# A change to a kernel

A Trainium2 kernel in raw Bass. Each change is traced through the code before it is run; then its result is given, and at the end why.

## The inputs

From the reference program:

~~~python
D_MODEL = 1024
BATCH = 1
SEQ = 256
DEPTH = 2
N_A = DEPTH // 2
N_B = DEPTH - N_A
HEAD_DIM = 64
N_MIX_HEADS = 12
N_KV_GROUPS = 2
HEADS_PER_GROUP = N_MIX_HEADS // N_KV_GROUPS
N_MEM_HEADS = 4
N_MEM = 256
L_CMP = 32
CMP_STRIDE = 16
CMP_HIDDEN = 256
L_SEL = 64
TOP_N = 16
WINDOW = 512
Q_BLOCK = 128
D_FF = 2816
CONV_WIDTH = 3
ROPE_THETA = 10000.0
EPS = 1e-6
NEG = -1e30
FORCE_BONUS = 1e4
MIX_W = N_MIX_HEADS * HEAD_DIM
MEM_W = N_MEM_HEADS * HEAD_DIM
BRANCH_KV_W = 6 * N_KV_GROUPS * HEAD_DIM
GATE_W = 3 * N_MIX_HEADS
A_IN = MIX_W + BRANCH_KV_W + GATE_W + MEM_W
B_IN = MIX_W + MEM_W
SHARED_W = 2 * MIX_W + N_MIX_HEADS
GRID_W = 64
CTX_LEN = 256
N_MIXERS = 3
NORM_EPS = 1e-6
N_MOD = 6
MLA_HEADS = 8
MLA_Q_LORA = 512
MLA_KV_LORA = 256
MLA_NOPE = 128
MLA_ROPE = 64
MLA_V = 128
CONV_DIM = D_MODEL
GQA_HEADS = 16
GQA_KV_HEADS = 8
GQA_HEAD_DIM = 128
MOE_GROUPS = 4
MOE_EXPERTS_PER_GROUP = 8
MOE_EXPERTS = MOE_GROUPS * MOE_EXPERTS_PER_GROUP
MOE_TOP_K = 2
MOE_FF = 512
def setup_inputs(seed=0):
    out = dict(first_inputs(seed))
    for name, value in second_inputs(seed + 1).items():
        if name != "x":
            out[name + "_2"] = value
    return out
def setup_inputs(seed=0):
    import zlib
    import numpy as np
    out = dict(_drawn_inputs(seed))
    spreads = {}
    factors = {'attn_norm': 3.7,
     'mem_norm': 8.0,
     'conv_b': 3.093,
     'a_gate_b': 8.0,
     'a_cmp_b1': 8.0,
     'a_cmp_b2': 4.691,
     'kv_norm': 3.705,
     'b_fgate': 32.208,
     'mla_g_q_2': 8.0,
     'mla_g_kv_2': 4.776,
     'moe_b_group_2': 20.368,
     'moe_b_expert_2': 10.257,
     'norm_ffn_g_2': 3.324}
    for name, (base, spread) in spreads.items():
        noise = np.random.default_rng([zlib.crc32(name.encode()), seed]).standard_normal(out[name].shape)
        drawn = base * np.exp(spread * noise) if base else spread * noise
        out[name] = __import__('jax').numpy.asarray(drawn.astype(out[name].dtype))
    for name, factor in factors.items():
        out[name] = (out[name] * factor).astype(out[name].dtype)
    return out
~~~

## The kernel

This version passes the check below. Parts that the changes do not touch are left out, as marked.

~~~python
from contextlib import ExitStack
import numpy as np
import concourse.bass as bass
from concourse import mybir
D = 1024
S = 256
L_CTX = 256
P = 128
KT = D // P
TC = S // P
EPS = 1e-6
DEPTH = 2
HD = 64
NH = 12
NG = 2
HPG = NH // NG
NM = 4
MIX_W = NH * HD
MEM_W = NM * HD
GATE_W = 3 * NH
KV0 = MIX_W
GATE0 = KV0 + 6 * NG * HD
QMEM0 = GATE0 + GATE_W
# ... lines 24 to 29 stand in the diff
TAPS = 3
SCALE_A = HD ** -0.5
NEG = -1e30
N_MOD = 6
QL, KVL = 512, 256
MH, NOPE, ROPE, VD = 8, 128, 64, 128
SCALE_M = (NOPE + ROPE) ** -0.5
GRID_W = 64
G, EPG = 4, 8
# ... lines 39 to 41 left out
ROWS = SLOTS * WIDE
FFK = FF // P
BPE = 3
CH = 4096
RING = 6
BANKS = 8
BW = 512
# ... lines 49 to 52 left out
ROUNDS = NB // WIDE
FAR = 4096.0
MOD_CHUNKS = N_MOD * D // BW
def stream_plan():
# ... lines 57 to 68 left out
    plan += [("mla_o", CH)] * 2
    plan += [("conv_in", KT * 384)] * KT + [("conv_out", CH)] * 2
# ... lines 71 to 77 stand in the diff
    return sum(PLAN[r][0] == name for r in RUN)
def width_of(name, i=0):
    return PLAN[RUN[first_of(name) + i]][1]
# ... lines 81 to 86 left out
def shape_constants():
# ... lines 88 to 91 left out
    s_, t_ = np.arange(P)[:, None], np.arange(P)[None, :]
# ... lines 93 to 96 left out
    half = HD // 2
# ... lines 98 to 101 left out
    end = (np.arange(N_CMP) * CMP_STRIDE + L_CMP - 1)
    rc = np.zeros((P, 2 * half), f)
    rc[:NG * N_CMP] = np.tile(cs[end].reshape(N_CMP, -1), (NG, 1))
# ... lines 105 to 112 left out
    ax = np.stack([np.cos(ang), np.sin(ang)], 1).astype(f)
    c["axial"] = ax.reshape(TC, P, 64).transpose(1, 0, 2).reshape(P, -1)
    q = np.zeros((P, 2), f)
# ... lines 116 to 122 stand in the diff
    r[:E, 0] = e[:, None] < e[None, :]
    r[:, 1] = WIDE * e // 2
    r[np.arange(E - 1), 2, e[1:]] = 1.0
# ... lines 126 to 136 left out
CONST_W = {"ident": P, "ones": P, "before": P, "causal": 2 * P, "axial": 128, "iota": P, "tokid": 4}
SMALL_W = {"gcols": KT * 7, "modg": KT * 4, "g_q": QL // P, "g_kv": KVL // P, "ccol": KT * 2, "conv3": KT * TAPS,
           "b_fgate": NH, "quarters": 2}
def two_blocks(nc, dram, out_x):
# ... lines 141 to 145 left out
    with ctx:
        def sb(name, shape, dt=fp32):
            return ctx.enter_context(nc.sbuf_tensor(name, shape, dt))
        WORK = 18944
        big = sb("big", [P, RING * CH + WORK])
        ring = big[:, 0:RING * CH].rearrange("p (r n) -> p r n", r=RING)
# ... lines 152 to 155 left out
        hT = sb("hT", [P, KT, 4 * P])
        const = {n: sb("c_" + n, [P, w]) for n, w in CONST_W.items()}
        small = {n: sb("s_" + n, [P, w]) for n, w in SMALL_W.items()}
# ... lines 159 to 167 left out
        ps = ctx.enter_context(nc.psum_tensor("ps", [P, BANKS, BW], fp32))
        y_rows = [nc.dram_tensor(f"y_rows{l}", [ROUNDS * ROWS, D], fp32, kind="Internal").ap() for l in range(DEPTH)]
        def area(lo, *shape, parts=P):
            n = int(np.prod(shape))
            assert lo + n <= WORK, (lo, shape)
            v = work[0:parts, lo:lo + n]
            names = "abcd"[:len(shape)]
            if len(shape) == 1:
                return v
            return v.rearrange(f"p ({' '.join(names)}) -> p {' '.join(names)}", **dict(zip(names, shape)))
# ... lines 178 to 189 left out
            def at(self, k):
                return k + self.base
# ... lines 192 to 194 left out
        const_loaded = ctx.enter_context(nc.semaphore("const_loaded"))
# ... lines 196 to 202 left out
        K = {n: Signal(n) for n in (
# ... lines 204 to 206 left out
            "ckv_turn_ready", "ckv_turned", "kpe_roped", "kpe_turn_ready", "kpe_turned", "qp_ready", "qp_copied_a",
# ... lines 208 to 214 stand in the diff
            "route_pe", "route_dve", "route_act", "y_fetched_0", "y_fetched_1", "hot_ready", "last_ready",
            "last_spread", "combined", "gate_diags", "gate_ready", "gate_copied", "zeros_ready", "rows_zeroed", "diag_done",
            "mod_landed_0", "mod_landed_1", "mod_used", "mod_ready", "mod_copied", "mod_summed", "mod_done")}
        chain = {"dve": 0, "act": 0}
        def link(v, ins):
            chain["dve"] += 1
            ins.then_inc(dve_step, 1)
            v.wait_ge(dve_step, chain["dve"])
# ... lines 223 to 226 left out
        def Stage(**counts):
            return {n: K[n].span(k) for n, k in counts.items()}
        def after(eng, *names):
            for name in names:
                for s in st[name].values():
                    if s.n:
                        eng.wait_ge(s.sem, s.end)
# ... lines 234 to 236 left out
        PX = 14336
# ... lines 238 to 241 left out
        projA = area(0, TC, A_IN)
        gates = area(3656, TC, NH, 3)
# ... lines 244 to 250 stand in the diff
        ropeT = area(4624, TC, 2, 32)
        rope_cmp = area(4752, 2, 32)
        cmp_bias = area(4816, TC, N_CMP)
        cmp_seen = area(4846, TC, N_CMP)
        hid = area(4876, 2, 2, NG * N_CMP)
        kcN = area(4996, HD)
        kcT = area(5060, NG * N_CMP)
        vcN = area(5090, NG, HD)
        kvmem = area(5304, TC, 2 * MEM_W)
        headsT = area(6328, 56, P)
        B_Q, B_QM, B_KM, B_K, B_CK = 0, 12, 16, 20, 28
        F_QM, F_KM, F_Q, F_K = 0, 4, 8, 32
        QN_BANKS = (0, 1, 3, 4)
        HT_END = 6328 + 36 * P
# ... lines 265 to 271 stand in the diff
        projB = area(0, TC, NH + NM, AUG)
# ... lines 273 to 281 left out
        mod_rows = hT[:, 6:8, 2 * P:4 * P]
# ... lines 283 to 327 left out
        QW = CH // 4
# ... lines 329 to 334 left out
        diag2 = area(15136, KT, P)
# ... lines 336 to 339 left out
        RB = 3 * CH
        U_ = TC * G
        R_ = TC + U_
# ... lines 343 to 346 left out
        bias = area(RB + 752, R_, EPG)
# ... lines 348 to 453 left out
        MOD_RUN = [[(m, 0) for m in range(MOD_CHUNKS)] + [(m, 1) for m in range(4)], [(m, 0) for m in range(MOD_CHUNKS)]]
# ... lines 455 to 459 left out
        st = {}
        def norm_stage(name, T, width=D, same_rows=False):
            n, new = T * max(1, width // BW), int(not same_rows)
            st[name] = Stage(squares_done=T * new, squares_summed=T * new, rvar_done=new, rstd_done=new, rows_scaled=T,
                             banks_ready=n, dve_evac=n)
        def raw_stage(name, dve, act=0, stats=True, diag=0):
            n = int(stats)
            st[name] = Stage(squares_done=2 * TC * n, rvar_done=n, rstd_done=n, rstd_ready=n, turn_ready=2 * TC, turned_v=dve,
                             turned_a=act, diag_done=diag, scales_ready=diag, scales_copied=diag)
        def evac_stage(name, n):
            st[name] = Stage(banks_ready=n, act_evac=(n + 1) // 2, dve_evac=n // 2)
# ... lines 471 to 474 left out
        def ffn_stage(name, loads=1):
# ... lines 476 to 483 left out
        def expert_stages(T, tag):
            nb = ROUNDS
            st["ent" + tag] = Stage(squares_done=2 * T, rvar_done=T, rstd_done=T, rstd_ready=T, turn_ready=2 * T,
                                    turned_a=2 * T, zdiag_done=1, z_ready=2, z_copied=2)
# ... lines 488 to 497 left out
        st["zero"] = Stage(zeros_ready=1, rows_zeroed=16 * DEPTH)
        raw_stage("normA0", 2 * TC)
        evac_stage("projA", -(-A_IN // BW) * TC)
# ... lines 501 to 509 stand in the diff
        raw_stage("normF0", 2 * TC, diag=1)
        ffn_stage("ffn0")
# ... lines 512 to 543 left out
        def col(t, c, c0, n=2 * HD):
            return t[:, c, c0:c0 + n]
        def twice(a):
            return (a, a)
        mem_k = [col(kvmem, c, j * 2 * HD) for j in range(NM // 2) for c in range(TC)]
        HEADS_A = [col(projA, c, j * 2 * HD) for j in range(NH // 2) for c in range(TC)]
# ... lines 550 to 562 stand in the diff
            def at(i):
                w, c = i // T, i % T
                return t[:, c, lo[w]:lo[w] + widths[w]], ps[:, i % BANKS, 0:widths[w]], 1.0
# ... lines 566 to 568 left out
        def by_token(r, at):
            def scaled(i):
                dst, src, _ = at(i)
# ... lines 572 to 574 left out
            def at(i):
                n = rows[i]
                return (headsT[0:n, 4 * i:4 * i + 4, :], ps[0:n, i % BANKS, :].rearrange("p (a b) -> p a b", a=4),
                        -SCALE_A if i in scaled else 1.0)
# ... lines 579 to 598 left out
        def _(sp):
            for c in range(TC):
                sp.dma_start(x_res[:, c, :], dram["x"][c * P:(c + 1) * P, :]).then_inc(x_loaded[c], 16)
            def load(n):
                if MOE_AT[0] <= n < MOE_AT[0] + RING:
                    done = st["moe0"]["quarter_done"]
                    sp.wait_ge(done.sem, done.at(12 * (ROUNDS - 1) + 4 * (n % BPE + 1)))
                elif n >= RING:
                    sp.wait_ge(chunk_used, n - RING + 1)
# ... lines 608 to 613 stand in the diff
                if whole and n0 < RING:
                    for u in range(RING):
                        load(n0 + u)
                    n0, count, whole = n0 + RING, count - RING, whole - 1
                if whole:
                    with sp.Fori(0, whole) as i:
                        for u in range(RING):
                            sp.wait_ge(chunk_used, i * RING + (n0 + u - RING + 1))
                            sp.dma_start(ring[:, (n0 + u) % RING, 0:w],
                                         dram["dense"][bass.ds(i * RING + (n0 + u + ahead), 1), :, 0:w]
                                         .rearrange("a p n -> p (a n)")).then_inc(slot_full[(n0 + u) % RING], 16)
                for n in range(n0 + whole * RING, n0 + count):
                    load(n)
            def loads(*names):
                for name in names:
                    n0, count = first_of(name), count_of(name)
                    if count > 2 * RING:
                        load_run(n0, count)
                    else:
                        for n in range(n0, n0 + count):
                            load(n)
            def load_experts(layer, tag, room):
# ... lines 636 to 639 left out
                def put(kind, e, q, half):
                    lo = half * (CH // 2)
# ... lines 642 to 664 left out
                sp.wait_ge(st["ent" + tag]["squares_done"].sem, st["ent" + tag]["squares_done"].end)
# ... lines 666 to 677 left out
            for q in range(3):
                sp.sem_inc(slot_full[6 + q], 16)
            load(0)
            load(1)
# ... lines 682 to 688 stand in the diff
            load_experts(0, "0", "mla_o")
            loads("conv_in", "conv_out")
            load_experts(1, "1", "conv_o")
            f = st["final"]
            for c in range(TC):
                sp.wait_ge(f["rows_scaled"].sem, f["rows_scaled"].at(c + 1))
                sp.dma_start(out_x[c * P:(c + 1) * P, :], x_res[:, c, :]).then_inc(stored, 16)
            sp.wait_ge(stored, 16 * TC)
        @block.tensor
        def _(pe):
            owed = [0]
            def mm(out, lhsT, rhs, start, stop, done=None):
                ins = nc.tensor.matmul(out, lhsT, rhs, start=start, stop=stop)
                if done is not None:
                    ins.then_inc(done, 1)
                elif owed[0]:
                    ins.then_inc(chunk_used, owed[0])
                    owed[0] = 0
            def tr_upper(out, rows, done=None):
                k = rows.shape[0]
                mm(out, rows, const["ident"][0:k, 0:k], True, True, done)
            def tr(out, rows, done=None):
                k = rows.shape[0]
                ins = nc.tensor.transpose(out, rows, const["ident"][0:k, 0:k])
                if done is not None:
                    ins.then_inc(done, 1)
                elif owed[0]:
                    ins.then_inc(chunk_used, owed[0])
                    owed[0] = 0
            nxt = [0]
            def take():
                n = nxt[0]
                nxt[0] += 1
                pe.wait_ge(slot_full[n % RING], landed_at(n))
                return ring[:, n % RING, :]
            def used(chunks=1):
                assert not owed[0]
                owed[0] = chunks
# ... lines 727 to 731 left out
            def norm(name, T, width=D):
# ... lines 733 to 735 left out
                for c in range(T):
                    pe.wait_ge(s["rows_scaled"].sem, s["rows_scaled"].at(c + 1))
                    for h in range(per):
                        i = c * per + h
                        if i >= 4:
                            pe.wait_ge(s["dve_evac"].sem, s["dve_evac"].at(i - 3))
# ... lines 742 to 748 stand in the diff
                    w = take()[:, 0:kt * cols].rearrange("p (k n) -> p k n", k=kt)
                    for c in range(T):
                        bank_free(s, i)
                        for k in range(kt):
                            if ready is not None and i < T and k % 4 == 0:
                                ready(c, k // 4)
# ... lines 755 to 760 stand in the diff
                    tr(ps[:, bank, k * P:(k + 1) * P], rows(c)[:, (4 * h + k) * P:(4 * h + k + 1) * P],
# ... lines 762 to 764 left out
                nc.tensor.matmul(ps[:, bank, 0:n], const["ones"][:], d, start=True, stop=True)\
# ... lines 766 to 774 left out
                                pe.wait_ge(s["dve_evac"].sem, s["dve_evac"].at(q + 1))
# ... lines 776 to 778 left out
                               s["banks_ready"].sem if k == KT - 1 else None)
                        i += 1
                    used()
            def heads(name, blocks, rows, after_two=None, bank0=0):
                s = st[name]
                for i in range(len(blocks) // 4):
# ... lines 785 to 787 left out
                    for j in range(4):
                        parts = blocks[4 * i + j]
                        parts = parts if isinstance(parts, tuple) else (parts,)
# ... lines 791 to 793 left out
                                                    s["banks_ready"].sem if j == 3 and q == len(parts) - 1 else None)
# ... lines 795 to 816 left out
                        pe.wait_ge(s["out_done"].sem, s["out_done"].at(g))
# ... lines 818 to 886 left out
                    ins.then_inc(s["banks_ready"].sem if t == FT - 1 else chunk_used, 1)
# ... lines 888 to 892 left out
                        ins = nc.tensor.matmul(ps[32 * q:32 * q + 32, 3, :], const["ones"][:, 0:32], mod_acc[i % 2][:, q, :],
                                               start=True, stop=True)
# ... lines 895 to 900 left out
                        ins = nc.tensor.transpose(ps[:, 2, t * P:(t + 1) * P], mod_sum[:, t * P:(t + 1) * P], const["ident"][:])
# ... lines 902 to 922 left out
                pe.wait_ge(s["gate_diags"].sem, s["gate_diags"].at(j + 1))
                for h in range(2):
                    mm(ps[:, bank + h, :], const["ones"][:], d[:, 4 * h:4 * h + 4, :], True, True, s["gate_ready"].sem)
            def entry(o_name, lhs, tag):
# ... lines 927 to 933 left out
                           s["banks_ready"].sem if k == KT - 1 else None)
                def rows_T(c, h):
                    pe.wait_ge(s["dve_evac"].sem, s["dve_evac"].at(2 * c + h + 1))
# ... lines 937 to 942 left out
                            pe.wait_ge(e["turned_a"].sem, e["turned_a"].at(2 * c + k // 4 + 1))
# ... lines 944 to 950 left out
                mm(ps[:, 3, 0:G + E], const["ones"][:], swS, True, True, r["route_pe"].sem)
# ... lines 952 to 962 left out
                for h in range(2):
                    cols = slice(h * BW, (h + 1) * BW)
                    mm(ps[:, 4 + h, :], zdiag, fN[:, 1, cols], True, False)
                    mm(ps[:, 4 + h, :], const["ident"][:], rowS[:, cols], False, True, e["z_ready"].sem)
            def route(name):
# ... lines 968 to 977 stand in the diff
                       s["route_pe"].sem if c == TC - 1 else None)
                for c in range(TC):
                    for q in range(c + 1):
                        mm(ps[:, 1, c * E:(c + 1) * E], const["before" if q == c else "ones"][:], M_all[:, q, :],
                           q == 0, q == c, s["route_pe"].sem if c == TC - 1 and q == c else None)
# ... lines 983 to 988 stand in the diff
                    mm(ps[0:1, 5, i * 64:i * 64 + NB], rt[0:E, 3, i:i + 1], past[0:E, :], True, True,
                       s["route_pe"].sem if i == 3 else None)
            def experts(name, T):
# ... lines 992 to 1003 left out
                def rows_T(b):
                    pe.wait_ge(s["rows_copied_a"].sem, s["rows_copied_a"].at(b + 1))
                    pe.wait_ge(s["rows_copied_v"].sem, s["rows_copied_v"].at(b + 1))
                    for h in range(2):
                        for k in range(4):
                            rows = xe[0:ROWS, :].rearrange("t (p k) -> t k p", k=KT)[:, 4 * h + k, :]
# ... lines 1010 to 1081 left out
            lhs = lambda k, c: hT[:, k, c * P:(c + 1) * P]
            lhs_o = lambda k, c: oT[:, k, c * P:(c + 1) * P]
            pe.wait_ge(first_loaded, 16 * len(FIRST))
# ... lines 1085 to 1092 left out
            a_cols = [width_of("a_in", i) // KT for i in range(count_of("a_in"))]
# ... lines 1094 to 1096 left out
            for c in range(TC):
                for h in range(2):
# ... lines 1099 to 1140 stand in the diff
                for h in range(NH):
                    g = h // HPG
                    lo = h % 2 * HD
                    mm(ps[:, 5 * c + h % 2, h // 2 * N_CMP:(h // 2 + 1) * N_CMP], headsT[lo:lo + HD, B_Q + h // 2 * TC + c, :],
                       kcT[lo:lo + HD, g * N_CMP:(g + 1) * N_CMP], True, True, s["cmp_ready"].sem if h == NH - 1 else None)
            for c in range(TC):
                pe.wait_ge(s["cmp_probs"].sem, s["cmp_probs"].at(c + 1))
                for q in range(3):
                    for h in range(4 * q, 4 * q + 4):
                        tr(ps[0:N_CMP, 2 + 3 * c + q, (h % 4) * P:(h % 4 + 1) * P], pcmp[:, c, h, :],
                           s["cmpT_ready"].sem if h % 4 == 3 else None)
# ... lines 1152 to 1157 left out
                    pe.wait_ge(s["dve_evac"].sem, s["dve_evac"].at(TC + q + 1))
# ... lines 1159 to 1165 left out
                    pe.wait_ge(t_["dve_evac"].sem, t_["dve_evac"].at(2 * c + h + 1))
# ... lines 1167 to 1188 left out
            pe.wait_ge(t_["dve_evac"].sem, t_["dve_evac"].end)
# ... lines 1190 to 1205 left out
                    pe.wait_ge(t_["dve_evac"].sem, t_["dve_evac"].at(2 * c + h + 1))
# ... lines 1207 to 1336 left out
                           k == KT - 1, s["banks_ready"].sem if f >= 1 and k == KT - 1 else None)
# ... lines 1338 to 1349 left out
        def _(act):
            for name in FIRST:
                act.dma_start({**const, **small}[name][:], dram[name]).then_inc(first_loaded, 16)
            def evac(name, n):
                s = st[name]
                for i in range(0, n, 2):
                    dst, src, factor = OUT[name](i)
                    act.wait_ge(s["banks_ready"].sem, s["banks_ready"].at(i + 1))
                    nc.scalar.activation(dst, src, ACT.Copy, scale=factor).then_inc(s["act_evac"].sem, 1)
# ... lines 1359 to 1410 left out
                        nc.scalar.copy(dst, src).then_inc(s["out_done"].sem, 1)
# ... lines 1412 to 1436 left out
                    act.wait_ge(s["gate_ready"].sem, s["gate_ready"].at(2 * j + h + 1))
# ... lines 1438 to 1503 left out
                        act.wait_ge(s["dve_evac"].sem, s["dve_evac"].at(n))
# ... lines 1505 to 1510 left out
                            .then_inc(e["turned_a"].sem, 1)
                root_of(1)
            def route(tag):
# ... lines 1514 to 1519 left out
                g2 = st["g2_" + tag]
                for h in range(2):
                    act.wait_ge(g2["gate_ready"].sem, g2["gate_ready"].at(h + 1))
                    nc.scalar.copy(gb2[:, 0, h * BW:(h + 1) * BW], ps[:, 7 - h, :]).then_inc(g2["gate_copied"].sem, 1)
# ... lines 1524 to 1535 left out
            act.wait_ge(const_loaded, CONST_LOADS * 16)
            nc.scalar.activation(small["ccol"][:], small["ccol"][:], ACT.Silu).then_inc(st["mod"]["route_act"].sem, 1)
            s = st["ropeA"]
            act.wait_ge(s["dve_evac"].sem, s["dve_evac"].at(1))
            nc.scalar.activation(gates.rearrange("p a b c -> p (a b c)"), gates.rearrange("p a b c -> p (a b c)"),
# ... lines 1541 to 1556 stand in the diff
                x = pcmp[:, c, :, :]
                nc.scalar.activation(x, x, ACT.Exp).then_inc(s["cmp_exp"].sem, 1)
# ... lines 1559 to 1579 left out
                ins.then_inc(s["turned_a"].sem, 1)
            squares_after(st["ffn0"]["dve_evac"], "normA1", by_tile)
# ... lines 1582 to 1671 left out
                act.wait_ge(s["banks_ready"].sem, s["banks_ready"].at(2 * t + 1))
                if t >= 2:
                    act.wait_ge(s["dve_evac"].sem, s["dve_evac"].at(t - 1))
                nc.scalar.copy(cbuf[:, t % 2, :, :], ps[:, 2 * t % CONV_BANKS, :].rearrange("p (a b) -> p a b", a=2))\
                    .then_inc(s["act_evac"].sem, 1)
# ... lines 1677 to 1684 left out
        def _(v):
            tt, ts, stt = nc.vector.tensor_tensor, nc.vector.tensor_scalar, nc.vector.scalar_tensor_tensor
            mult, add, sub = ALU.mult, ALU.add, ALU.subtract
            def evac(name, n, first=0):
                s = st[name]
                for i in range(first + 1, n, 2):
                    dst, src, factor = OUT[name](i)
                    v.wait_ge(s["banks_ready"].sem, s["banks_ready"].at(i + 1))
                    ts(dst, src, factor, None, mult).then_inc(s["dve_evac"].sem, 1)
# ... lines 1694 to 1735 left out
                    v.wait_ge(s["banks_ready"].sem, s["banks_ready"].at(i + 1))
                    tt(out, out, ps[:, i % BANKS, :], add).then_inc(s["dve_evac"].sem, 1)
# ... lines 1738 to 1758 left out
                            v.wait_ge(s["banks_ready"].sem, s["banks_ready"].at(per * c))
# ... lines 1760 to 1762 left out
                        v.wait_ge(s["banks_ready"].sem, s["banks_ready"].at(i + 1))
# ... lines 1764 to 1768 left out
                            tt(out, src, wide(gain(c)), mult).then_inc(s["dve_evac"].sem, 1)
                        else:
                            link(v, tt(out, src, wide(gain(c)), mult))
                            tt(out, out, wide(shift(c)), add).then_inc(s["dve_evac"].sem, 1)
# ... lines 1773 to 1924 left out
                v.wait_ge(s["banks_ready"].sem, s["banks_ready"].end)
# ... lines 1926 to 1928 left out
                        tt(out, out, ps[:, 4 + 2 * c + h, :], add).then_inc(s["dve_evac"].sem, 1)
                    if beside is not None:
                        v.wait_ge(s["dve_evac"].sem, s["dve_evac"].at(2 * c + 2))
# ... lines 1932 to 1939 left out
                       cols.unsqueeze(2).broadcast_to([P, KT, P]), mult).then_inc(s["gate_diags"].sem, 1)
# ... lines 1941 to 1946 left out
                   mod[:, layer, 5 * KT:6 * KT, 0].unsqueeze(2).broadcast_to([P, KT, P]), mult).then_inc(g2["gate_diags"].sem, 1)
# ... lines 1948 to 1963 left out
                        v.wait_ge(s["banks_ready"].sem, s["banks_ready"].at(i + 1))
                        link(v, tt(prodO[:, i % 2, :], ps[:, i, :], gate_row[layer][:, h * BW:(h + 1) * BW], mult))
                        tt(out, out, prodO[:, i % 2, :], add).then_inc(s["dve_evac"].sem, 1)
# ... lines 1967 to 1970 left out
                            v.wait_ge(s["dve_evac"].sem, s["dve_evac"].at(i + 1))
# ... lines 1972 to 1978 left out
                ts(zdiag, const["ident"][:], rstd_x[:, 1:2], None, mult).then_inc(e["zdiag_done"].sem, 1)
# ... lines 1980 to 2078 left out
            def experts(name, T):
# ... lines 2080 to 2173 left out
                parts = [(lat(c)[:, h * BW:(h + 1) * BW], c, h) for c in range(T) for h in range(2)]
# ... lines 2175 to 2187 left out
            v.wait_ge(first_loaded, 16 * len(FIRST))
# ... lines 2189 to 2198 left out
            evac("projA", 2 * TC)
            v.wait_ge(const_loaded, CONST_LOADS * 16)
            e = st["projA"]
# ... lines 2202 to 2213 stand in the diff
            ins.then_inc(s["dve_evac"].sem, 1)
            for c in range(TC):
                for b in range(2):
# ... lines 2217 to 2219 left out
                    ins = rope(k[:, :, 0, :], k[:, :, 1, :], cs(0), cs(1),
                               [rtmp4[:, i, 0:NG * 32].rearrange("p (h x) -> p h x", h=NG) for i in range(4)])
# ... lines 2222 to 2258 stand in the diff
            per_head = lambda a: a.unsqueeze(2).broadcast_to([P, NH, N_CMP])
            for c in range(TC):
                pc, m, w = pcmp[:, c, :, :], cst[:, c, :, 0], cst[:, c, :, 1]
                v.wait_ge(s["cmp_ready"].sem, s["cmp_ready"].at(c + 1))
# ... lines 2263 to 2267 left out
                tt(pc, pc, per_head(m), sub).then_inc(s["cmp_sub"].sem, 1)
                v.wait_ge(s["cmp_exp"].sem, s["cmp_exp"].at(c + 1))
# ... lines 2270 to 2274 left out
                tt(pc, pc, per_head(w), mult).then_inc(s["cmp_probs"].sem, 1)
            for i in range(3 * TC):
                c, q = i // 3, i % 3
                v.wait_ge(s["cmpT_ready"].sem, s["cmpT_ready"].at(i + 1))
                nc.vector.tensor_copy(pcT[0:N_CMP, 4 * q:4 * q + 4, c * P:(c + 1) * P],
                                      ps[0:N_CMP, 2 + i, :].rearrange("p (a b) -> p a b", a=4))\
                    .then_inc(s["cmpT_done"].sem, 1)
# ... lines 2282 to 2450 left out
            for t in range(KT):
                w = lambda tap: small["conv3"][:, t * TAPS + tap:t * TAPS + tap + 1]
                v.wait_ge(s["act_evac"].sem, s["act_evac"].at(t + 1))
                v.wait_ge(s["banks_ready"].sem, s["banks_ready"].at(2 * t + 2))
# ... lines 2455 to 2459 left out
                tt(zT[:, t, :], z, cbuf[:, t % 2, 1, :], mult).then_inc(s["dve_evac"].sem, 1)
            after(v, "conv")
            moe("conv_o", 1)
            closing_norm("final")
# ... lines 2464 to 2472 stand in the diff
                    pool.dma_start(dst, src).then_inc(s["aux_loaded"].sem, 16)
# ... lines 2474 to 2526 left out
            pool.wait_ge(d.sem, d.at(12 * (ROUNDS - 1) + 8))
# ... lines 2528 to 2534 stand in the diff
def tiles(w):
# ... lines 2536 to 2552 left out
    for kind in range(2):
        w = i["a_cmp_w1"][0, kind].reshape(2, 16, HD, CMP_HID)
        for half in range(2):
# ... lines 2556 to 2582 left out
    dense = np.zeros((len(PLAN), P, CH), np.float32)
# ... lines 2584 to 2625 left out
    dram = {n: nc.dram_tensor("in_" + n, a.shape, mybir.dt.from_np(a.dtype), kind="ExternalInput").ap()
            for n, a in arrays.items()}
# ... lines 2628 to 2631 left out
~~~

## The check

Each version is built for the chip and then run in the instruction-level simulator with its race detector on. The run must end, and the outputs must be finite and agree with the reference within bounds. A version can fail by a data race, a semaphore race, a deadlock, NaN or inf, wrong values, a read of memory that it has not written, or a refusal by the build. The simulator fills memory that was never written with NaN and refuses most reads of bytes that still belong to an earlier tile. The race detector takes semaphore waits and drains, with what follows from them, as order. Queue order serves between TensorE's matmuls and transposes, except in the row-tile case below; on another engine it does not order a compute instruction's write after an earlier compute instruction's read, whatever the distance. It also counts as data races, when nothing orders them, two engines on one PSUM bank and 32-partition quadrant, reads included; two matmuls from different row tiles of one tiling mode into one bank and quadrant; and two Pool instructions in which different Q7 cores both read or both write the same 16 partitions, the cores being counted from each operand's start partition. A wait on an engine's compute instruction covers its earlier compute instructions. Most reads of SBUF or PSUM bytes last written under another tensor's name are refused, padding included.

## Change 1, to the kernel above

~~~diff
--- before.py
+++ after.py
@@ -24,6 +24,7 @@
 A_IN = QMEM0 + MEM_W
 L_CMP, CMP_STRIDE, CMP_HID = 32, 16, 256
 N_CMP = (S - L_CMP) // CMP_STRIDE + 1
+CMP_COLS = (NG - 1) * (S // CMP_STRIDE) + N_CMP
 SHARED_W = 2 * MIX_W + NH
 D_FF = 2816
 FT = D_FF // P
@@ -71,7 +72,9 @@
     return plan
 PLAN = stream_plan()
 MOD_AT = [next(r for r, (n, _) in enumerate(PLAN) if n == name) for name in ("mod0", "mod1")]
-RUN = [r for r, (n, _) in enumerate(PLAN) if n not in ("mod0", "mod1")]
+ROWS_OF = {name: [r for r, (n, _) in enumerate(PLAN) if n == name] for name, _ in PLAN}
+FIRST_RUNS = ROWS_OF["a_in"] + ROWS_OF["cmp"][::2] + ROWS_OF["mem0"]
+RUN = FIRST_RUNS + [r for r, (n, _) in enumerate(PLAN) if n not in ("a_in", "cmp", "mem0", "mod0", "mod1")]
 def first_of(name):
     return next(i for i, r in enumerate(RUN) if PLAN[r][0] == name)
 def count_of(name):
@@ -116,7 +119,8 @@
     q[0::P // 4, 0] = q[1::P // 4, 1] = 1.0
     c["quarters"] = q
     n = NG * N_CMP
-    c["fold"] = (s_ % (P // 4) == np.arange(n)[None, :]).astype(f)
+    at = np.arange(n) // N_CMP * (S // CMP_STRIDE) + np.arange(n) % N_CMP
+    c["fold"] = (s_ % (P // 4) == at[None, :]).astype(f)
     c["iota"] = np.tile(np.arange(P, dtype=f), (P, 1))
     e = np.arange(E)
     r = np.zeros((P, 4, E), f)
@@ -208,7 +212,8 @@
             "qp_copied_v", "q_roped", "qp_turn_ready", "qp_turned_a", "qp_turned_v", "qn_ready", "qn_scaled",
             "uk_ready", "uk_scaled", "uv_ready", "uv_scaled", "squares_summed", "rvar_done", "rstd_done", "rows_scaled", "banks_ready", "act_evac", "dve_evac",
             "scores_ready", "max_done", "exp_done", "probs_done", "probsT_ready", "probsT_done_a", "probsT_done_v", "out_ready",
-            "out_done", "cmp_ready", "cmp_sub", "cmp_exp", "cmp_probs", "cmpT_ready", "cmpT_done",
+            "out_done", "upper_landed_0", "upper_landed_1", "win_ready", "win_done", "cmp_zeroed", "hid_ready", "hid_copied", "fold_ready", "gelu_done",
+            "kc_ready", "kc_done", "cmp_ready", "cmp_sub", "cmp_exp", "cmp_probs", "cmpT_ready", "cmpT_done",
             "up_ready", "up_copied", "conv_step", "conv_a", "conv_b", "silu_done", "gated", "aux_loaded",
             "pick_step", "pick_ready", "rows_ready", "rows_copied_a", "rows_copied_v", "weights_picked", "last_turned", "xT_ready", "xT_done", "side1_copied", "side2_copied", "half_landed", "quarter_done",
             "gate_silu", "hidden_done", "hT_ready", "hT_done", "y_ready", "y_stored",
@@ -244,7 +249,8 @@
         pcmp = area(3728, TC, NH, N_CMP)
         cst = area(4088, TC, NH, 2)
         w2sb = area(4136, 2, 2, HD)
-        posT = area(4392, 2, L_CMP, parts=64)
+        pos2 = area(4392, 2, CMP_STRIDE)
+        cmp_sum = area(PX, 2, CMP_HID)
         b1c = area(4456, 2, 2)
         b2r = area(4460, 2, HD)
         gate_br = area(4588, GATE_W)
@@ -265,7 +271,6 @@
         fold = area(HT_END + NH * 2 * P, NG * N_CMP)
         bmod = area(PX - DEPTH * N_MOD * KT, DEPTH, N_MOD * KT)
         assert HT_END + NH * 2 * P + NG * N_CMP <= PX - DEPTH * N_MOD * KT
-        windows = area(HT_END, 2, L_CMP, NG * N_CMP, parts=64)
         pcT = area(HT_END, NH, 2 * P)
         rtmp4 = area(XH, 4, 384)
         AUG = HD + 2
@@ -501,9 +506,9 @@
         raw_stage("normM0", 2 * TC)
         st["ropeA"] = Stage(dve_evac=2, act_evac=1)
         evac_stage("mem0", TC)
-        evac_stage("headsA", 36 // 4)
-        st["cmp1"] = Stage(dve_evac=6, banks_ready=4, act_evac=2)
-        st["cmp2"] = Stage(banks_ready=4, dve_evac=4)
+        evac_stage("headsA", 28 // 4)
+        st["cmp1"] = Stage(upper_landed_0=16, upper_landed_1=16, win_ready=2, win_done=2, cmp_zeroed=1, hid_ready=2, hid_copied=2, fold_ready=2, gelu_done=2)
+        st["cmp2"] = Stage(kc_ready=4, kc_done=4)
         st["cmpatt"] = Stage(cmp_ready=TC, cmp_sub=TC, cmp_exp=TC, cmp_probs=TC, cmpT_ready=3 * TC, cmpT_done=3 * TC)
         attn_stage("nsa")
         st["wo0"] = Stage(banks_ready=2 * TC, dve_evac=2 * TC)
@@ -550,13 +555,11 @@
         HEADS_A += [col(projA, c, QMEM0 + j * 2 * HD) for j in range(NM // 2) for c in range(TC)] + mem_k
         HEADS_A += [twice(col(projA, c, KV0 + ((2 + 2 * b) * NG + g) * HD, HD)) for g in range(NG) for b in range(2)
                     for c in range(TC)]
-        HEADS_A += [col(projA, c, KV0 + (kind * NG + g) * HD, HD) for kind in range(2) for g in range(NG)
-                    for c in range(TC)]
         HEADS_B = [(projB[:, c, NH + 2 * j, 0:HD], projB[:, c, NH + 2 * j + 1, 0:HD]) for j in range(NM // 2)
                    for c in range(TC)] + mem_k
         HEADS_B += [projB[:, c, h, :] for h in range(NH) for c in range(TC)]
         HEADS_B += [kS[:, c, h, :] for h in range(NH) for c in range(TC)]
-        ROWS_A = [P] * 7 + [HD] * 2
+        ROWS_A = [P] * 7
         ROWS_B = [P] * 2 + [AUG] * 12
         def rows_out(t, T, widths):
             lo = [sum(widths[:i]) for i in range(len(widths))]
@@ -608,6 +611,8 @@
                 name, w = PLAN[RUN[n]]
                 parts = HD if name == "cmp" else P
                 sp.dma_start(ring[0:parts, n % RING, 0:w], dram["dense"][RUN[n], 0:parts, 0:w]).then_inc(slot_full[n % RING], 16)
+                if name == "cmp":
+                    sp.dma_start(ring[HD:P, n % RING, 0:w], dram["dense"][RUN[n] + 1, 0:HD, 0:w])                        .then_inc(st["cmp1"][f"upper_landed_{n - first_of('cmp')}"].sem, 16)
             def load_run(n0, count):
                 w, ahead = PLAN[RUN[n0]][1], RUN[n0] - n0
                 whole = count // RING
@@ -682,7 +687,7 @@
             sp.dma_start(c_res[:], dram["mem"].rearrange("(c p) d -> p c d", p=P)).then_inc(mem_loaded, 16)
             for n in range(2, count_of("a_in")):
                 load(n)
-            loads("mem0", "cmp", "wo0", "ffn0", "b_in", "shared", "mem1", "wo1")
+            loads("cmp", "mem0", "wo0", "ffn0", "b_in", "shared", "mem1", "wo1")
             after(sp, "normM1")
             sp.dma_start(c_res[:], dram["ctx"].rearrange("(c p) d -> p c d", p=P)).then_inc(ctx_loaded, 16)
             loads("ffn1", "dq", "dkv", "uqn", "uqp", "ukv", "mla_o")
@@ -742,7 +747,7 @@
                         for k in range(kk):
                             tr(ps[:, i % 4, k * P:(k + 1) * P], xh[:, c % 2, (h * 4 + k) * P:(h * 4 + k + 1) * P],
                                s["banks_ready"].sem if k == kk - 1 else None)
-            def rows_gemm(name, lhs, T, chunks, kt=KT, first=0, bank0=0, ready=None):
+            def rows_gemm(name, lhs, T, chunks, kt=KT, first=0, bank0=0, ready=None, between=None):
                 s = st[name]
                 i = first
                 for cols in chunks:
@@ -755,6 +760,8 @@
                             mm(ps[:, (bank0 + i) % BANKS, 0:cols], lhs(k, c), w[:, k, :], k == 0, k == kt - 1,
                                s["banks_ready"].sem if k == kt - 1 else None)
                         i += 1
+                        if between is not None and c == 0:
+                            between()
                     used()
             def raw_T(s, rows, c, h, bank):
                 for k in range(4):
@@ -968,10 +975,6 @@
                 s = st[name]
                 g2 = st["g2_" + name[-1]]
                 e = st["ent" + name[-1]]
-                pe.wait_ge(g2["gate_diags"].sem, g2["gate_diags"].end)
-                pe.wait_ge(e["turned_a"].sem, e["turned_a"].end)
-                for h in range(2):
-                    mm(ps[:, 7 - h, :], const["ones"][:], diag2[:, 4 * h:4 * h + 4, :], True, True, g2["gate_ready"].sem)
                 pe.wait_ge(s["route_dve"].sem, s["route_dve"].at(4))
                 for c in range(TC):
                     mm(ps[0:E, 2, 0:P], M_all[:, c, :], const["ones"][:], c == 0, c == TC - 1,
@@ -983,6 +986,10 @@
                 pe.wait_ge(s["route_dve"].sem, s["route_dve"].at(5))
                 mm(ps[:, 3, 0:E], nbT[0:E, :], rt[0:E, 0, :], True, True)
                 mm(ps[:, 3, E:2 * E], nbT[0:E, :], const["ones"][0:E, 0:E], True, True, s["route_pe"].sem)
+                pe.wait_ge(g2["gate_diags"].sem, g2["gate_diags"].end)
+                pe.wait_ge(e["turned_a"].sem, e["turned_a"].end)
+                for h in range(2):
+                    mm(ps[:, 7 - h, :], const["ones"][:], diag2[:, 4 * h:4 * h + 4, :], True, True, g2["gate_ready"].sem)
                 pe.wait_ge(e["z_copied"].sem, e["z_copied"].end)
                 pe.wait_ge(s["route_dve"].sem, s["route_dve"].at(6))
                 for i in range(4):
@@ -1099,42 +1106,55 @@
                     raw_T(s, mem_rows, c, h, 4 + 2 * c + h)
             rows_gemm("projA", lhs, TC, a_cols[1:2], first=2)
             pe.wait_ge(s["turned_v"].sem, s["turned_v"].end)
-            rows_gemm("projA", lhs, TC, a_cols[2:], first=4)
-            s = st["projA"]
-            for e in ("act_evac", "dve_evac"):
-                pe.wait_ge(s[e].sem, s[e].at(1))
-            rows_gemm("mem0", lambda k, c: hT[:, k, S + c * P:S + (c + 1) * P], TC, [BW])
+            rows_gemm("projA", lhs, TC, a_cols[2:3], first=4)
+            s, e = st["cmp1"], st["projA"]
+            for name in ("act_evac", "dve_evac"):
+                pe.wait_ge(e[name].sem, e[name].at(2))
+            for kind in range(2):
+                for g in range(NG):
+                    for c in range(TC):
+                        rows, lo = col(projA, c, KV0 + (kind * NG + g) * HD, HD), g * S + c * P
+                        tr(ps[0:HD, kind, lo:lo + P], rows)
+                        skip = CMP_STRIDE if c == 0 else 0
+                        lo += skip - CMP_STRIDE
+                        mm(ps[HD:P, kind, lo:lo + P - skip], rows, const["ident"][:, skip:P], True, True,
+                           s["win_ready"].sem if g == NG - 1 and c else None)
+            rows_gemm("projA", lhs, TC, a_cols[3:], first=6)
+            pe.wait_ge(s["cmp_zeroed"].sem, s["cmp_zeroed"].end)
+            for kind in range(2):
+                pe.wait_ge(s["win_done"].sem, s["win_done"].at(kind + 1))
+                upper = s[f"upper_landed_{kind}"]
+                pe.wait_ge(upper.sem, upper.end)
+                w = take().rearrange("p (j n) -> p j n", n=CMP_HID)
+                u = headsT[:, B_CK + 4 * kind:B_CK + 4 * kind + 4, :].rearrange("p a (m b) -> p (a m) b", b=CMP_STRIDE)
+                for j in range(CMP_STRIDE):
+                    q = (j % 4) * (P // 4)
+                    mm(ps[q:q + CMP_COLS, 2 + kind, 0:CMP_HID], u[:, 0:CMP_COLS, j], w[:, j, :],
+                       j < 4, j >= 12, s["hid_ready"].sem if j == CMP_STRIDE - 1 else None)
+                used()
+            def fold_quarters():
+                for kind in range(2):
+                    pe.wait_ge(s["hid_copied"].sem, s["hid_copied"].at(kind + 1))
+                    for t in range(2):
+                        mm(ps[:, 4 + kind, t * (P // 4):t * (P // 4) + NG * N_CMP], cmp_sum[:, kind, t * P:(t + 1) * P], fold, True, True,
+                           s["fold_ready"].sem if t == 1 else None)
+            rows_gemm("mem0", lambda k, c: hT[:, k, S + c * P:S + (c + 1) * P], TC, [BW], between=fold_quarters)
+            pe.wait_ge(e["dve_evac"].sem, e["dve_evac"].end)
+            pe.wait_ge(s["gelu_done"].sem, s["gelu_done"].end)
+            s = st["cmp2"]
+            for t in range(2):
+                mm(ps[0:NG * N_CMP, 7, 0:HD], hid[:, 0, t, :], w2sb[:, 0, t, :], t == 0, t == 1,
+                   s["kc_ready"].sem if t else None)
+            for g in range(NG):
+                for t in range(2):
+                    mm(ps[0:N_CMP, 7, (1 + g) * HD:(2 + g) * HD], hid[:, 1, t, g * N_CMP:(g + 1) * N_CMP], w2sb[:, 1, t, :], t == 0,
+                       t == 1, s["kc_ready"].sem if t else None)
             after(pe, "projA", "mem0", "ropeA")
             heads("headsA", HEADS_A, ROWS_A)
+            pe.wait_ge(s["kc_done"].sem, s["kc_done"].at(3))
+            tr(ps[0:HD, 7, S:S + NG * N_CMP], kcN[0:NG * N_CMP, :])
+            tr_upper(ps[HD:P, 7, S:S + NG * N_CMP], kcN[0:NG * N_CMP, :], s["kc_ready"].sem)
             after(pe, "headsA")
-            s = st["cmp1"]
-            for kind in range(2):
-                for half in range(2):
-                    pe.wait_ge(s["dve_evac"].sem, s["dve_evac"].at(2 * kind + half + 1))
-                    w = take()[0:HD, :].rearrange("p (j n) -> p j n", n=CMP_HID)
-                    for j in range(16):
-                        q = (j % 4) * (P // 4)
-                        mm(ps[q:q + NG * N_CMP, 4 + kind, 0:CMP_HID], windows[:, kind, 16 * half + j, :], w[:, j, :],
-                           half == 0 and j < 4, half == 1 and j >= 12,
-                           s["banks_ready"].sem if half == 1 and j == 15 else None)
-                    used()
-            for kind in range(2):
-                pe.wait_ge(s["dve_evac"].sem, s["dve_evac"].at(kind + 5))
-                for t in range(2):
-                    mm(ps[:, 2 * kind + t, 0:NG * N_CMP], mod_rows[:, kind, t * P:(t + 1) * P], fold, True, True,
-                       s["banks_ready"].sem if t == 1 else None)
-            s = st["cmp2"]
-            after(pe, "cmp1")
-            for t in range(2):
-                mm(ps[0:NG * N_CMP, 4, 0:HD], hid[:, 0, t, :], w2sb[:, 0, t, :], t == 0, t == 1,
-                   s["banks_ready"].sem if t else None)
-            for g in range(NG):
-                for t in range(2):
-                    mm(ps[0:N_CMP, 5 + g, 0:HD], hid[:, 1, t, g * N_CMP:(g + 1) * N_CMP], w2sb[:, 1, t, :], t == 0,
-                       t == 1, s["banks_ready"].sem if t else None)
-            pe.wait_ge(s["dve_evac"].sem, s["dve_evac"].at(3))
-            tr(ps[0:HD, 7, 0:NG * N_CMP], kcN[0:NG * N_CMP, :])
-            tr_upper(ps[HD:P, 7, 0:NG * N_CMP], kcN[0:NG * N_CMP, :], s["banks_ready"].sem)
             s = st["cmpatt"]
             after(pe, "cmp2")
             for c in range(TC):
@@ -1541,16 +1561,16 @@
                                  ACT.Sigmoid).then_inc(s["act_evac"].sem, 1)
             act.wait_ge(st["normM0"]["rstd_ready"].sem, st["normM0"]["rstd_ready"].end)
             evac("mem0", TC)
+            s = st["cmp1"]
+            for kind in range(2):
+                act.wait_ge(s["fold_ready"].sem, s["fold_ready"].at(kind + 1))
+                for t in range(2):
+                    ins = nc.scalar.activation(hid[:, kind, t, :], ps[:, 4 + kind, t * (P // 4):t * (P // 4) + NG * N_CMP],
+                                               ACT.Gelu_apprx_tanh, bias=b1c[:, kind, t:t + 1])
+                ins.then_inc(s["gelu_done"].sem, 1)
             after(act, "mem0", "ropeA")
-            evac("headsA", 36 // 4)
-            s = st["cmp1"]
+            evac("headsA", 28 // 4)
             after(act, "headsA")
-            for kind in range(2):
-                act.wait_ge(s["banks_ready"].sem, s["banks_ready"].at(kind + 3))
-                for t in range(2):
-                    ins = nc.scalar.activation(hid[:, kind, t, :], ps[:, 2 * kind + t, 0:NG * N_CMP],
-                                               ACT.Gelu_apprx_tanh, bias=b1c[:, kind, t:t + 1])
-                ins.then_inc(s["act_evac"].sem, 1)
             s = st["cmpatt"]
             for c in range(TC):
                 act.wait_ge(s["cmp_sub"].sem, s["cmp_sub"].at(c + 1))
@@ -2202,12 +2222,21 @@
             s = st["ropeA"]
             v.wait_ge(e["act_evac"].sem, e["act_evac"].at(2))
             v.wait_ge(e["dve_evac"].sem, e["dve_evac"].at(2))
+            cmp1 = st["cmp1"]
+            nc.vector.memset(ps[:, 2:4, 0:CMP_HID], 0.0).then_inc(cmp1["cmp_zeroed"].sem, 1)
             for c in range(TC):
                 q = projA[:, c, 0:MIX_W].rearrange("p (h f x) -> p h f x", h=NH, f=2)
                 cs = lambda i: ropeT[:, c, i, :].unsqueeze(1).broadcast_to([P, NH, 32])
                 link(v, rope(q[:, :, 0, :], q[:, :, 1, :], cs(0), cs(1),
                              [rtmp4[:, i, :].rearrange("p (h x) -> p h x", h=NH) for i in range(4)]))
-            evac("projA", 4 * TC, 2 * TC)
+            evac("projA", 3 * TC, 2 * TC)
+            for kind in range(2):
+                v.wait_ge(cmp1["win_ready"].sem, cmp1["win_ready"].at(kind + 1))
+                tt(headsT[:, B_CK + 4 * kind:B_CK + 4 * kind + 4, :].rearrange("p a (m b) -> p (a m) b", b=CMP_STRIDE),
+                   ps[:, kind, :].rearrange("p (m b) -> p m b", b=CMP_STRIDE),
+                   pos2[:, kind, :].unsqueeze(1).broadcast_to([P, BW // CMP_STRIDE, CMP_STRIDE]), add)\
+                    .then_inc(cmp1["win_done"].sem, 1)
+            evac("projA", 4 * TC, 3 * TC)
             after(v, "projA")
             for c in range(TC):
                 ins = tt(gates[:, c].rearrange("p a b -> p (a b)"), projA[:, c, GATE0:GATE0 + GATE_W], gate_br, add)
@@ -2222,37 +2251,27 @@
                     if (c, b) != (TC - 1, 1):
                         link(v, ins)
             ins.then_inc(s["dve_evac"].sem, 1)
+            for kind in range(2):
+                v.wait_ge(cmp1["hid_ready"].sem, cmp1["hid_ready"].at(kind + 1))
+                nc.vector.tensor_copy(cmp_sum[:, kind, :], ps[:, 2 + kind, 0:CMP_HID])\
+                    .then_inc(cmp1["hid_copied"].sem, 1)
             after(v, "ropeA")
             evac("mem0", TC)
             after(v, "mem0")
-            evac("headsA", 36 // 4)
-            after(v, "headsA")
-            s = st["cmp1"]
-            nc.vector.memset(ps[:, 4:6, 0:CMP_HID], 0.0)
-            for kind in range(2):
-                u = headsT[0:HD, B_CK + 4 * kind:B_CK + 4 * kind + 4, :].rearrange("p (g c) (m b) -> p g (c m) b", g=NG, b=16)
-                for a in range(2):
-                    for g in range(NG):
-                        out = windows[:, kind, 16 * a:16 * a + 16, g * N_CMP:(g + 1) * N_CMP].rearrange("p b n -> p n b")
-                        ins = tt(out, u[:, g, a:a + N_CMP, :],
-                                 posT[:, kind, 16 * a:16 * a + 16].unsqueeze(1).broadcast_to([HD, N_CMP, 16]), add)
-                    ins.then_inc(s["dve_evac"].sem, 1)
-            for kind in range(2):
-                v.wait_ge(s["banks_ready"].sem, s["banks_ready"].at(kind + 1))
-                nc.vector.tensor_copy(mod_rows[:, kind, :], ps[:, 4 + kind, 0:CMP_HID]).then_inc(s["dve_evac"].sem, 1)
-            after(v, "cmp1")
             s = st["cmp2"]
             n = NG * N_CMP
-            v.wait_ge(s["banks_ready"].sem, s["banks_ready"].at(1))
-            link(v, tt(kcN[0:n, :], ps[0:n, 4, 0:HD], b2r[0:n, 0, :], add))
+            v.wait_ge(s["kc_ready"].sem, s["kc_ready"].at(3))
+            link(v, tt(kcN[0:n, :], ps[0:n, 7, 0:HD], b2r[0:n, 0, :], add))
             kc = kcN[0:n, :].rearrange("p (f x) -> p f x", f=2)
             rope(kc[:, 0, :], kc[:, 1, :], rope_cmp[0:n, 0, :], rope_cmp[0:n, 1, :],
-                 [rtmp4[0:n, i, 0:32] for i in range(4)]).then_inc(s["dve_evac"].sem, 1)
+                 [rtmp4[0:n, i, 0:32] for i in range(4)]).then_inc(s["kc_done"].sem, 1)
             for g in range(NG):
-                v.wait_ge(s["banks_ready"].sem, s["banks_ready"].at(2 + g))
-                tt(vcN[0:N_CMP, g, :], ps[0:N_CMP, 5 + g, 0:HD], b2r[0:N_CMP, 1, :], add).then_inc(s["dve_evac"].sem, 1)
-            v.wait_ge(s["banks_ready"].sem, s["banks_ready"].at(4))
-            ts(kcT, ps[:, 7, 0:n], -1.0, None, mult).then_inc(s["dve_evac"].sem, 1)
+                tt(vcN[0:N_CMP, g, :], ps[0:N_CMP, 7, (1 + g) * HD:(2 + g) * HD], b2r[0:N_CMP, 1, :], add)\
+                    .then_inc(s["kc_done"].sem, 1)
+            evac("headsA", 28 // 4)
+            after(v, "headsA")
+            v.wait_ge(s["kc_ready"].sem, s["kc_ready"].at(4))
+            ts(kcT, ps[:, 7, S:S + n], -1.0, None, mult).then_inc(s["kc_done"].sem, 1)
             s = st["cmpatt"]
             after(v, "cmp2")
             row = lambda a: a.unsqueeze(1).broadcast_to([P, NH, N_CMP])
@@ -2464,9 +2483,12 @@
         @block.gpsimd
         def _(pool):
             for name, dst in CONST_DST(const, small, dict(
-                    bmod=bmod, w2=w2sb, posT=posT, b1=b1c, b2=b2r, gate_b=gate_br, rope=ropeT, rope_cmp=rope_cmp,
+                    bmod=bmod, w2=w2sb, b1=b1c, b2=b2r, gate_b=gate_br, rope=ropeT, rope_cmp=rope_cmp,
                     cmp_bias=cmp_bias, cmp_seen=cmp_seen, fold=fold)):
                 pool.dma_start(dst, dram[name]).then_inc(const_loaded, 16)
+            for a in range(2):
+                pool.dma_start(pos2[a * HD:(a + 1) * HD, :, :], dram["posT"][:, :, a * CMP_STRIDE:(a + 1) * CMP_STRIDE])\
+                    .then_inc(const_loaded, 16)
             def aux(name, pairs):
                 s = st[name]
                 for dst, src in pairs:
@@ -2528,7 +2550,7 @@
             aux("final", [(fg_row, dram["final_g"])])
 CONSTS = ("ident", "ones", "before", "causal", "axial", "iota", "tokid")
 FIRST = ("ident", "gcols")
-CONST_LOADS = len(CONSTS) + len(SMALL_W) + 11 - len(FIRST)
+CONST_LOADS = len(CONSTS) + len(SMALL_W) + 12 - len(FIRST)
 def CONST_DST(const, small, extra):
     out = [(n, const[n][:]) for n in CONSTS if n not in FIRST] + [(n, small[n][:]) for n in SMALL_W if n not in FIRST]
     return out + [(n, extra[n]) for n in extra]
~~~

### Trace

**Step 1. The hunks in order.**
- `CMP_COLS` = 16 + 15 = 31.
- `RUN` now begins with `a_in`, every second `cmp` row, then `mem0`.
- `fold` tests `at`, which is 0..14 and 16..30.
- New signals: `upper_landed_0/1`, `win_*`, `cmp_zeroed`, `hid_*`, `fold_ready`, `gelu_done`, `kc_*`.
- `posT` becomes `pos2` (words 4392..4424, 128 partitions). `cmp_sum` is at 14336..14848. `windows` is removed.
- `headsA` drops to 7 groups; stages `cmp1` and `cmp2` get new counts; `HEADS_A` and `ROWS_A` are cut.
- SP adds a second DMA per `cmp` chunk and loads `cmp` before `mem0`.
- `rows_gemm` gains `between`.
- `route` moves the gate matmuls (banks 7, 6) later.
- PE, ACT and DVE carry the compression inside the projections, on banks 0..5 and 7.
- Pool loads `pos2` by two DMAs; `CONST_LOADS` uses 12.

**Step 2. Chunk order and slots.** `A_IN` = 1572 + 256 = 1828, so 4 chunks, n = 0..3. `cmp` takes n = 4, 5 and `mem0` n = 6. SP loads in that order, and PE takes `a_in` 0..3, then two `cmp`, then `mem0`. The orders agree. For n = 4 the upper signal index is 4 − 4 = 0, for n = 5 it is 1, each raised by 16 and waited to its end by `pe.wait_ge(upper.sem, upper.end)`. `RUN[n] + 1` names half 1 of the same kind, as the packing loops kind outside half; its data is in rows 0..63. `mem0` goes to slot 0 after `chunk_used` 1. Every later chunk index falls by 2; `load` and `load_run` use n, `n % RING` and `RUN[n0] - n0`, so they follow. `MOE_AT` and `landed_at` are not printed.

**Step 3. `chunk_used`.** `used()` asserts that nothing is owed. After chunk 2, the first window `tr` has no `done` and pays. After chunk 3, `cmp` matmul j = 0 pays; after kind 0, j = 0 of kind 1; after kind 1, the first `mem0` matmul; after `mem0`, the `cmp2` matmul t = 0. No assertion is met and no increment is lost.

**Step 4. Window transposes.** Do banks 0, 1 still hold projections? PE waits `act_evac` 2 (i = 0, 2) and `dve_evac` 2 (i = 1, 3), so both banks are drained and columns 768..1024 of `projA` are written. Lower half: tokens at g·256 + c·128. Upper half for c = 0: `lo` = g·256, width 112, tokens 16..127. For c = 1: `lo` = g·256 + 112, width 128, tokens 128..255. Upper columns 240..255 of each group are not rewritten. Are they unwritten memory? Projections i = 0 and 1 wrote all 512 columns of banks 0 and 1 on all partitions, under `ps`. The PSUM page of the Trainium skill says that `first_mm` clears bits and not data, so they are old finite values.

**Step 5. Window copy.** `win_ready` rises after each kind's last matmul, so it reaches 2. DVE reads bank 0 while PE writes bank 1, then bank 1 while PE writes banks 6, 7. The output is [128, 32, 16] into `headsT` slots 28..31 and 32..35; `pos2` holds positions 0..15 below and 16..31 above. `headsA` now fills slots 0..27 only, so nothing overwrites these before PE reads them.

**Step 6. Hidden products.** `u[:, 0:31, j]` gives M = 31 and K = 128. Column m is token 16m + j below and 16m + 16 + j above, matched with w1[j] and w1[16+j]. The four quadrants each start at j = 0..3 and end at j = 12..15, so no start clears another quadrant. Column 15 is finite rubbish. Partition 31 of each quadrant is not written by PE; `memset(ps[:, 2:4, 0:CMP_HID], 0.0)` covers it. That memset follows waits for `act_evac` 2 and `dve_evac` 2, which release banks 2 and 3, and PE waits `cmp_zeroed`.

**Step 7. Fold.** DVE copies banks 2, 3 to `cmp_sum` on `hid_ready`. `fold` picks rows with p % 32 equal to `at`, leaving out 15 and 31; zero times finite is zero. PE writes banks 4, 5 after `hid_copied`, and DVE got there past `after(v, "projA")`, so both earlier evacuations are done. ACT reads bank 4 on count 1 while PE writes bank 5. `fold_quarters` reads `s` when called, inside the `mem0` product and before `s = st["cmp2"]`. The name is still `cmp1`.

**Step 8. Could `cmp_sum` share words with `rtmp4`?** The copy comes before `after(v, "ropeA")`, so an overlap would be a write after an earlier DVE read with nothing between. `rtmp4` starts at `XH`, defined in lines left out. The printed lines put `bmod` just below 14336 and nothing of this phase in 14336..14848, so no fault is shown. The same goes for any early user of slots 28..35.

**Step 9. Circular waits.** PE needs `hid_copied` between the two `mem0` rows. DVE reaches that copy after ropeA's own work, which needs only `projA` finished. ACT evacuates `projA` i = 4 and 6, does the sigmoid, evacuates `mem0` row 0, then waits `fold_ready`. PE does row 0 first, then the fold, then row 1, which DVE evacuates afterwards. Then PE waits `gelu_done`. No cycle. Banks 0, 1 for `mem0` are free because PE has passed `win_done` 2.

**Step 10. `cmp2` on bank 7.** PE waits `projA` `dve_evac` to its end (i = 7). Three groups run one after another, so a later start clears only finished groups. `kc_ready` reaches 3, and only then does DVE read. DVE raises `kc_done` to 3 before it evacuates `headsA`; PE issues seven heads in banks 0..6, then waits 3 and writes columns 256..286 of bank 7. `kc_ready` becomes 4 and `kcT` raises `kc_done` to 4. Both totals equal the stage. No collision, as DVE's reads are finished.

**Step 11. Heads.** 12 + 4 + 4 + 8 = 28 blocks, 7 groups; ACT does i = 0, 2, 4, 6, DVE 1, 3, 5, matching `evac_stage`. DVE's `projA` calls now give i = 5 and then 7, none lost.

**Step 12. Constants.** Ten extras remain, plus two `pos2` DMAs: 12. DVE passes `const_loaded` before using `pos2`, and PE reads `fold` after `hid_copied`, which follows.

**Step 13. `route`.** Does dropping the early `turned_a` wait expose banks 1, 2? The printed entry code waits `turned_a` up to 2·1 + 1 + 1 = 4, its whole count, before its last router products, and bank 2 is also behind `route_dve` 4. Could ACT, held at `gate_ready`, owe DVE something for `route_dve` 4 or 5? ACT's lines around the copy are partly left out; the printed ones show no such debt.

**Step 14. Weighing.** No printed line gives a fault. The riskiest new access is DVE's read of whole banks 0 and 1 with partly old upper columns: the full-width projections wrote those bytes, and the `fold` test on `at` removes the false window. What remains open is the hidden address of `XH` and ACT's order in `route`. The forecast is a pass.

Verdict before the run: it passes the check (chance of passing: 77 in 100).

### Result

The version passed the check. It also gave the right result on a Trainium2 chip.

## Why change 1 passed

A near version failed with a semaphore race:

~~~text
SemaphoreRace: PE (I-1117) waits for semaphore $186 upper_landed >= 16, which can be met by SP (I-63) (incremented it to 16) and also by SP (I-65) (incremented it to 32): on hardware the wait may pass after either.
~~~

From that version to this one:

~~~diff
--- before.py
+++ after.py
@@ -213,5 +213,5 @@
             "uk_ready", "uk_scaled", "uv_ready", "uv_scaled", "squares_summed", "rvar_done", "rstd_done", "rows_scaled", "banks_ready", "act_evac", "dve_evac",
             "scores_ready", "max_done", "exp_done", "probs_done", "probsT_ready", "probsT_done_a", "probsT_done_v", "out_ready",
-            "out_done", "upper_landed", "win_ready", "win_done", "cmp_zeroed", "hid_ready", "hid_copied", "fold_ready", "gelu_done",
+            "out_done", "upper_landed_0", "upper_landed_1", "win_ready", "win_done", "cmp_zeroed", "hid_ready", "hid_copied", "fold_ready", "gelu_done",
             "kc_ready", "kc_done", "cmp_ready", "cmp_sub", "cmp_exp", "cmp_probs", "cmpT_ready", "cmpT_done",
             "up_ready", "up_copied", "conv_step", "conv_a", "conv_b", "silu_done", "gated", "aux_loaded",
@@ -508,5 +508,5 @@
         evac_stage("mem0", TC)
         evac_stage("headsA", 28 // 4)
-        st["cmp1"] = Stage(upper_landed=32, win_ready=2, win_done=2, cmp_zeroed=1, hid_ready=2, hid_copied=2, fold_ready=2, gelu_done=2)
+        st["cmp1"] = Stage(upper_landed_0=16, upper_landed_1=16, win_ready=2, win_done=2, cmp_zeroed=1, hid_ready=2, hid_copied=2, fold_ready=2, gelu_done=2)
         st["cmp2"] = Stage(kc_ready=4, kc_done=4)
         st["cmpatt"] = Stage(cmp_ready=TC, cmp_sub=TC, cmp_exp=TC, cmp_probs=TC, cmpT_ready=3 * TC, cmpT_done=3 * TC)
@@ -613,5 +613,5 @@
                 sp.dma_start(ring[0:parts, n % RING, 0:w], dram["dense"][RUN[n], 0:parts, 0:w]).then_inc(slot_full[n % RING], 16)
                 if name == "cmp":
-                    sp.dma_start(ring[HD:P, n % RING, 0:w], dram["dense"][RUN[n] + 1, 0:HD, 0:w])                        .then_inc(st["cmp1"]["upper_landed"].sem, 16)
+                    sp.dma_start(ring[HD:P, n % RING, 0:w], dram["dense"][RUN[n] + 1, 0:HD, 0:w])                        .then_inc(st["cmp1"][f"upper_landed_{n - first_of('cmp')}"].sem, 16)
             def load_run(n0, count):
                 w, ahead = PLAN[RUN[n0]][1], RUN[n0] - n0
@@ -1124,10 +1124,11 @@
             for kind in range(2):
                 pe.wait_ge(s["win_done"].sem, s["win_done"].at(kind + 1))
-                pe.wait_ge(s["upper_landed"].sem, s["upper_landed"].at(16 * (kind + 1)))
+                upper = s[f"upper_landed_{kind}"]
+                pe.wait_ge(upper.sem, upper.end)
                 w = take().rearrange("p (j n) -> p j n", n=CMP_HID)
                 u = headsT[:, B_CK + 4 * kind:B_CK + 4 * kind + 4, :].rearrange("p a (m b) -> p (a m) b", b=CMP_STRIDE)
                 for j in range(CMP_STRIDE):
                     q = (j % 4) * (P // 4)
-                    mm(ps[q:q + CMP_COLS, 2, kind * CMP_HID:(kind + 1) * CMP_HID], u[:, 0:CMP_COLS, j], w[:, j, :],
+                    mm(ps[q:q + CMP_COLS, 2 + kind, 0:CMP_HID], u[:, 0:CMP_COLS, j], w[:, j, :],
                        j < 4, j >= 12, s["hid_ready"].sem if j == CMP_STRIDE - 1 else None)
                 used()
@@ -1136,6 +1137,5 @@
                     pe.wait_ge(s["hid_copied"].sem, s["hid_copied"].at(kind + 1))
                     for t in range(2):
-                        lo = (2 * kind + t) * (P // 4)
-                        mm(ps[:, 3, lo:lo + NG * N_CMP], cmp_sum[:, kind, t * P:(t + 1) * P], fold, True, True,
+                        mm(ps[:, 4 + kind, t * (P // 4):t * (P // 4) + NG * N_CMP], cmp_sum[:, kind, t * P:(t + 1) * P], fold, True, True,
                            s["fold_ready"].sem if t == 1 else None)
             rows_gemm("mem0", lambda k, c: hT[:, k, S + c * P:S + (c + 1) * P], TC, [BW], between=fold_quarters)
@@ -1566,6 +1566,5 @@
                 act.wait_ge(s["fold_ready"].sem, s["fold_ready"].at(kind + 1))
                 for t in range(2):
-                    lo = (2 * kind + t) * (P // 4)
-                    ins = nc.scalar.activation(hid[:, kind, t, :], ps[:, 3, lo:lo + NG * N_CMP],
+                    ins = nc.scalar.activation(hid[:, kind, t, :], ps[:, 4 + kind, t * (P // 4):t * (P // 4) + NG * N_CMP],
                                                ACT.Gelu_apprx_tanh, bias=b1c[:, kind, t:t + 1])
                 ins.then_inc(s["gelu_done"].sem, 1)
@@ -2225,5 +2224,5 @@
             v.wait_ge(e["dve_evac"].sem, e["dve_evac"].at(2))
             cmp1 = st["cmp1"]
-            nc.vector.memset(ps[:, 2, :], 0.0).then_inc(cmp1["cmp_zeroed"].sem, 1)
+            nc.vector.memset(ps[:, 2:4, 0:CMP_HID], 0.0).then_inc(cmp1["cmp_zeroed"].sem, 1)
             for c in range(TC):
                 q = projA[:, c, 0:MIX_W].rearrange("p (h f x) -> p h f x", h=NH, f=2)
@@ -2255,5 +2254,5 @@
             for kind in range(2):
                 v.wait_ge(cmp1["hid_ready"].sem, cmp1["hid_ready"].at(kind + 1))
-                nc.vector.tensor_copy(cmp_sum[:, kind, :], ps[:, 2, kind * CMP_HID:(kind + 1) * CMP_HID])\
+                nc.vector.tensor_copy(cmp_sum[:, kind, :], ps[:, 2 + kind, 0:CMP_HID])\
                     .then_inc(cmp1["hid_copied"].sem, 1)
             after(v, "ropeA")
@@ -2262,5 +2261,5 @@
             s = st["cmp2"]
             n = NG * N_CMP
-            v.wait_ge(s["kc_ready"].sem, s["kc_ready"].at(1))
+            v.wait_ge(s["kc_ready"].sem, s["kc_ready"].at(3))
             link(v, tt(kcN[0:n, :], ps[0:n, 7, 0:HD], b2r[0:n, 0, :], add))
             kc = kcN[0:n, :].rearrange("p (f x) -> p f x", f=2)
@@ -2268,5 +2267,4 @@
                  [rtmp4[0:n, i, 0:32] for i in range(4)]).then_inc(s["kc_done"].sem, 1)
             for g in range(NG):
-                v.wait_ge(s["kc_ready"].sem, s["kc_ready"].at(2 + g))
                 tt(vcN[0:N_CMP, g, :], ps[0:N_CMP, 7, (1 + g) * HD:(2 + g) * HD], b2r[0:N_CMP, 1, :], add)\
                     .then_inc(s["kc_done"].sem, 1)
~~~

The easiest place to break was the second `cmp` DMA. SP starts one for n = 4 and one for n = 5, in slots 4 and 5, and neither has to wait for the other. Each now raises its own signal by 16, through `f"upper_landed_{n - first_of('cmp')}"`, and PE does `pe.wait_ge(upper.sem, upper.end)`.

The near version gave both to `upper_landed` and waited for 16, then 32. The message names that pair: the wait for 16 can be met by I-63 or by I-65. The rule comes from the message and from the Trainium skill's DMA page: a DMA adds its 16 as separate engine completions, so two in flight on one semaphore can together reach 16 before the first has landed. Separate signals remove this.

The other hunks change something the message does not name. There both kinds shared bank 2 and both folds shared bank 3, so PE's second kind could likely meet DVE's copy of the first in one bank. `2 + kind` and `4 + kind` separate them, and `kc_ready` at 3 keeps DVE off bank 7 until all three groups end. No run shows those races.

The trace in hindsight. The forecast was right. Step 2 decided it: index 0 for n = 4 and 1 for n = 5, each "raised by 16 and waited to its end". It did not say why a shared count would fail. Steps 5, 7 and 10 traced the bank handovers correctly; step 6 showed banks 2 and 3 released but did not remark that DVE copies one while PE fills the other. Step 14 ranked the old upper columns first, not the upper-half DMAs. Step 8 rested on the unprinted `XH`, step 13 on partly unprinted ACT lines, and step 2 left `MOE_AT` and `landed_at` open; the pass settles these for the check, and the right result on the chip agrees.

To carry over. When a change adds DMAs that can be in flight together, check that no intermediate wait counts on a semaphore they share. When matmul results are handed over piece by piece, check that the reader's PSUM bank is not the one being written next, unless a wait orders the read and that write.
